# A change to a kernel

A Trainium2 kernel in raw Bass. Each change is traced through the code before it is run; then its result is given, and at the end why.

## The inputs

From the reference program:

~~~python
D_MODEL = 1024
BATCH = 1
SEQ = 256
DEPTH = 2
GRID_W = 64
CTX_LEN = 256
HEAD_DIM = 64
ATTN_SCALE = HEAD_DIM ** -0.5
BLOCK = 128
N_MIX_HEADS = D_MODEL // HEAD_DIM
A_HEADS = N_MIX_HEADS // 2
A_KV_HEADS = A_HEADS // 4
A_WINDOW = 128
B_HEADS = N_MIX_HEADS - A_HEADS
NA_KH_MAX = 8
NA_KW = 16
NA_QCOLS = 16
NA_KCOLS = 32
C_HEADS = D_MODEL // (2 * HEAD_DIM)
C_VDIM = 2 * HEAD_DIM
ROPE_THETA = 10000.0
ROPE_AXIS_DIM = HEAD_DIM // 2
FF_DIM = 256 * math.ceil(8 * D_MODEL / (3 * 256))
N_EXPERTS = 8
TOP_K = 2
EXPERT_FF = 7 * D_MODEL // 2
LN_EPS = 1e-5
N_EVEN = (DEPTH + 1) // 2
N_ODD = DEPTH // 2
DN_ALPHA = (2 * DEPTH) ** 0.25
DN_BETA = (8 * DEPTH) ** -0.25
MASK_VALUE = -1e30
A_Q = A_HEADS * HEAD_DIM
A_KV = A_KV_HEADS * HEAD_DIM
B_W = B_HEADS * HEAD_DIM
AB_SPLITS = [A_Q, A_Q + A_KV, A_Q + 2 * A_KV, A_Q + 2 * A_KV + B_W, A_Q + 2 * A_KV + 2 * B_W]
AB_IN = A_Q + 2 * A_KV + 3 * B_W
AB_OUT = A_Q + B_W
C_QK = C_HEADS * 2 * HEAD_DIM
~~~

The reference program's inputs, by name, type and shape:

~~~text
x: float32 [1, 256, 1024]
c: float32 [1, 1024]
ctx: float32 [1, 256, 1024]
c_ctx: float32 [1024]
w_mod: float32 [2, 1024, 6144]
b_mod: float32 [2, 6144]
ln_g: float32 [2, 2, 1024]
ln_b: float32 [2, 2, 1024]
w_in_ab: float32 [1, 1024, 2304]
w_out_ab: float32 [1, 1024, 1024]
sink_a: float32 [1, 8]
rpb_b: float32 [1, 8, 15, 31]
w_in_c: float32 [1, 1024, 3072]
w_out_c: float32 [1, 1024, 1024]
lam_c: float32 [1, 4, 64]
subln_c: float32 [1, 128]
w_ffn_up: float32 [1, 1024, 5632]
w_ffn_down: float32 [1, 2816, 1024]
w_router: float32 [1, 1024, 8]
w_exp_up: float32 [1, 8, 1024, 7168]
w_exp_down: float32 [1, 8, 3584, 1024]
~~~

## The kernel

This version passes the check below. Parts that the changes do not touch are left out, as marked.

~~~python
import math
from contextlib import ExitStack
import numpy as np
import concourse.bass as bass
from concourse import mybir
F32 = mybir.dt.float32
F32R = mybir.dt.float32r
U32 = mybir.dt.uint32
I32 = mybir.dt.int32
ALU = mybir.AluOpType
ACT = mybir.ActivationFunctionType
AX = mybir.AxisListType
P = 128
D = 1024
KT = D // P
SEQ = 256
CTX = 256
BLK = 4
TOK = BLK * P
DEPTH = 2
# ... lines 21 to 31 left out
FT = FF // P
DU = 1 + (FT - 2) // 4
# ... lines 34 to 37 left out
ALPHA = (2 * DEPTH) ** 0.25
SCALE = HD ** -0.5
# ... lines 40 to 56 stand in the diff
PARTS = SEQ // LANE
NC = NE * PARTS
# ... lines 59 to 63 left out
def shape_constants():
    cn = np.zeros((P, C_ALL), np.float32)
# ... lines 66 to 83 left out
    half = HD // 2
    inv = np.float32(10000.0) ** (-np.arange(0, half, 2, dtype=np.float32) / np.float32(half))
    ar = (t // GRID_W).astype(np.float32)[:, None] * inv
    ac = (t % GRID_W).astype(np.float32)[:, None] * inv
    ang = np.concatenate([ar, ar, ac, ac], -1).astype(np.float32)
# ... lines 89 to 96 stand in the diff
    cm = np.zeros((P, CM_ALL), np.float32)
    cm[:, M_TRI:M_TRI + P] = np.triu(np.ones((P, P), np.float32), 1)
    cm[:, M_IOTA:M_IOTA + BIG] = np.arange(BIG, dtype=np.float32)
    cm[:, M_I32:M_I32 + P] = np.arange(P) % LANE
    cm[:, M_ONE:M_ONE + P] = 1.0
    cm[:, M_SUM:M_SUM + LANE] = np.tile(np.eye(LANE, dtype=np.float32), (P // LANE, 1))
# ... lines 103 to 116 left out
def trunk(nc, x, ctx_in, vecs, consts, item_consts, w_mod, ln_g, ln_b, w_in_ab, w_out_ab, sink_a, rpb, w_in_c,
          w_out_c, lam_c, subln, w_up, w_down, w_router, w_eup, w_edown, out):
    ctx = ExitStack()
    with ctx:
# ... lines 121 to 125 left out
        K = 1024
# ... lines 127 to 129 left out
        ROWS_AT = sb("ROWS_AT", [P, KT, TOK], F32, 32 * K)
# ... lines 131 to 133 left out
        CN = sb("CN", [P, C_ALL], F32, 112 * K)
# ... lines 135 to 137 left out
        VT = sb("VT", [P, 160], F32, o); o += 640
        ST = sb("ST", [P, KT, LANE], F32, o); o += 1024
        MODC = sb("MODC", [P, DEPTH, 48, 2], F32, o); o += 768
# ... lines 141 to 148 left out
        ROWS_PRE = sb("ROWS_PRE", [P, 2, 512], F32, R0 + 58 * K)
# ... lines 150 to 156 left out
        S = sb("S", [P, 2, 4, 512], F32, R0 + 58 * K)
# ... lines 158 to 202 left out
        BACKR = sb("BACKR", [P, 5, 2 * P], F32R, 112 * K + 512)
# ... lines 204 to 258 left out
        GW = SM[:, 224:240].rearrange("p (b e) -> p b e", b=2)
        SLOTW = lambda n: SM[:, 368 + n:369 + n]
# ... lines 261 to 270 stand in the diff
        def move_chunk(w, n0, kh):
            chunks.append(("m", w[kh * 512:(kh + 1) * 512, n0:n0 + 512].rearrange("(k p) n -> p k n", p=P)))
        wi = w_in_ab[0]
        for n0 in (0, 256, 512, 768, 1024, 1280, 1536):
            stat_chunk(wi, n0)
        move_chunk(wi, 1792, 0)
        move_chunk(wi, 1792, 1)
        C_OUT0 = len(chunks)
# ... lines 279 to 285 left out
        C_DN = len(chunks)
        units = [(nh, u, 2 if u == 0 else 4, 0 if u == 0 else 4 * u - 2) for nh in range(2) for u in range(DU)]
# ... lines 288 to 303 left out
        m_next = 0
        for part in (("mod", 0), ("mod", 1), ("mod", 2), ("weight", 0), ("mod", 3), ("weight", 1),
                     ("mod", 4), ("mod", 5), ("mod", 6), ("mod", 7)):
            loads.append(part)
# ... lines 308 to 322 stand in the diff
            return RAW[:, pos[kind, c] % RING, :]
        def landed(kind, c):
            if (kind, c) in early:
                return s_early[c], 16
            return s_landed[pos[kind, c] % RING], 16 * (pos[kind, c] // RING + 1)
        def kview(kind, t):
            k = {"s": 8, "m": 4, "h": 2}[kind]
            return t[:, 0:CW // 2 if kind == "h" else CW].rearrange("p (k n) -> p k n", k=k)
# ... lines 331 to 340 left out
        s_modused = sem("mod_chunk_used")
# ... lines 342 to 348 left out
        s_modrow = sem("mod_row_copied")
        s_modcol = sem("mod_columns_in_psum")
        s_modc = sem("mod_columns_ready")
# ... lines 352 to 456 left out
        s_lam = sem("lambda_exp_input")
        s_lame = sem("lambda_exp_done")
# ... lines 459 to 465 stand in the diff
        def n_keys(l, b):
            return CTX if l == 0 and b < 2 else TOK
        def pts_before(gi):
            return 4 * gi if gi <= NG0 else 4 * NG0 + 2 * (gi - NG0)
# ... lines 470 to 596 left out
        def _(sp):
            sp.dma_start(VR[:, :], vecs[0:112, :]).then_inc(s_const, 16)
            sp.dma_start(VRN[:, :], vecs[112:160, :]).then_inc(s_const, 16)
            sp.dma_start(CN[:, :], consts).then_inc(s_const, 16)
            def load_tokens(half):
                cols = slice(half * 512, (half + 1) * 512)
                for b in range(2):
                    sp.dma_start(X[:, b, cols], ctx_in[0, b * P:(b + 1) * P, cols]).then_inc(s_x[half], 16)
# ... lines 605 to 612 stand in the diff
                    before, cb = order_of[pos[what, c] - RING]
                    sp.wait_ge(s_lo if before == "weight" else s_modused, cb + 1)
                if what == "mod":
                    load_mod(c)
                else:
                    kind, src = chunks[c]
                    sp.dma_start(kview(kind, raw(what, c)), src).then_inc(landed(what, c)[0], 16)
                if (what, c) == ("weight", 1):
                    load_tokens(1)
            sp.wait_ge(s_lo, C_MOE)
            sp.wait_ge(s_tab, 1)
            def load_experts(i, phase):
                e = {}
                for q, (who, what, st, h) in enumerate(order):
# ... lines 627 to 631 left out
                    if q >= MRING or not isinstance(i, int):
                        sp.wait_ge(*chunk_used(q - MRING, i))
# ... lines 634 to 637 left out
                    sp.dma_start(expert_raw(q), src.rearrange("e p n -> p (e n)")).then_inc(s_mland[q % MRING], 16)
# ... lines 639 to 644 left out
            sp.wait_ge(*chunk_used(2 - MRING, last_i + 1))
            sp.dma_start(LNR3[:, 0, :], ln_g[1, 1].partition_broadcast(P)).then_inc(s_lnr3, 16)
            sp.dma_start(LNR3[:, 1, :], ln_b[1, 1].partition_broadcast(P)).then_inc(s_lnr3, 16)
            for n, (b, half) in enumerate(((2, 0), (2, 1), (3, 0), (3, 1))):
                cols = slice(half * 512, (half + 1) * 512)
                sp.wait_ge(s_fin, n + 1)
                sp.dma_start(out[0, (b - 2) * P:(b - 1) * P, cols], X[:, b, cols]).then_inc(s_out, 16)
            sp.wait_ge(s_out, 64)
        @block.gpsimd
        def _(gp):
            gp.memset(ZP[:, :], 0.0).then_inc(s_zp, 1)
            gp.memset(ZERO[:, :], 0.0).then_inc(s_zero, 1)
            gp.memset(ST[:, :, 2:LANE], 0.0).then_inc(s_stz, 1)
            gp.dma_start(SINK[:, :], sink_a[0].partition_broadcast(P)).then_inc(s_small, 16)
            gp.dma_start(LAMP[:, :], lam_c[0].rearrange("a b -> (a b)").partition_broadcast(P)).then_inc(s_small, 16)
            gp.dma_start(SUBC[:, :], subln[0].rearrange("(p o) -> p o", o=1)).then_inc(s_small, 16)
            gp.wait_ge(s_zp, 1)
            for h in range(B_HEADS):
# ... lines 663 to 669 stand in the diff
            fb = fbias.rearrange("(h r) c z -> r h (c z)", h=B_HEADS)
            for r in range(ROWS):
# ... lines 672 to 677 left out
            for p in range(3):
                if p % 2 == 0:
                    gp.wait_ge(s_otr, 16 if p == 0 else 20)
                else:
                    gp.wait_ge(s_ln, ln_before[p])
                gp.dma_start(LNR[:, 0, :], ln_g[p // 2, p % 2].partition_broadcast(P)).then_inc(s_lnr, 16)
                gp.dma_start(LNR[:, 1, :], ln_b[p // 2, p % 2].partition_broadcast(P)).then_inc(s_lnr, 16)
                if p == 2:
                    gp.dma_start(CM[:, :], item_consts).then_inc(s_cm, 16)
                    gp.memset(WR[:, :, :], 0.0).then_inc(s_wz, 1)
                    gp.wait_ge(s_wz, 1)
                    gp.dma_start(WR[:, :, 0:NE], w_router[0].rearrange("(k p) e -> p k e", p=P)).then_inc(s_wr, 16)
            for b in (2, 3):
                xb = X[:, b, :]
                gp.wait_ge(s_lnr, 96)
                gp.wait_ge(s_xh, ln_before[2] + b - 1)
                gp.wait_ge(s_hps, h_before[3] + 2 * (b - 1))
                gp.tensor_tensor(xb, xb, LNR[:, 0, :], ALU.mult).then_inc(s_gpx, 1)
                gp.wait_ge(s_gpx, b - 1)
                gp.tensor_tensor(xb, xb, LNR[:, 1, :], ALU.add).then_inc(s_ln, 1)
            gp.wait_ge(s_sel, 1)
            for part in range(4):
                gp.memset(ACC[part][:, :], 0.0).then_inc(s_ini, 1)
        @block.tensor
        def _(pe):
            mm = nc.tensor.matmul
            def mm3(ps, ah, al, bh, bl, start, stop):
                mm(ps, ah, bh, start=start, stop=False)
                mm(ps, ah, bl, start=False, stop=False)
                return mm(ps, al, bh, start=False, stop=stop)
# ... lines 708 to 726 stand in the diff
                    pe.wait_ge(s_x[dt // 4], 64)
                    if dt >= 6:
# ... lines 729 to 733 left out
            def first_half(t, w, j, ks):
                for k in ks:
                    if t == 0:
                        pe.wait_ge(s_hr, k + 1)
                    cols = slice(j * P, (j + 1) * P)
                    mm3(PS[:, tile_bank(0, t), :], kview("s", WH[:, w, :])[:, k, cols], kview("s", WL[:, w, :])[:, k, cols],
                        HH[:, k, :], HL[:, k, :], k == 0, False)
# ... lines 741 to 770 stand in the diff
                pe.wait_ge(s_ln, ln_before[h])
                for dt in range(KT):
# ... lines 773 to 786 left out
            def h_halves():
                for n, b in enumerate(ln_blocks(0)):
# ... lines 789 to 794 left out
                    for dt in range(KT):
                        bank, at = half_place(1, turn, dt)
                        last = nc.tensor.transpose(PS[:, bank, at + j * P:at + (j + 1) * P],
                                                   X[:, b, dt * P:(dt + 1) * P], ident)
                        if j == 1:
                            last.then_inc(s_hps, 1)
# ... lines 801 to 808 stand in the diff
                    last = nc.tensor.transpose(PS[:, bank, at + n * P:at + (n + 1) * P],
                                               X[:, ln_blocks(1)[n], dt * P:(dt + 1) * P], ident)
                    if n == 1:
                        last.then_inc(s_hps, 1)
            def turn_context(part):
# ... lines 814 to 818 left out
                for dt in range(4 * part, 4 * part + 4):
                    bank, at = half_place(2, 1, dt)
# ... lines 821 to 824 left out
            def early_pair(ps, h, w, q, toks):
# ... lines 826 to 828 left out
                for j in range(2):
                    cols = slice(j * P, (j + 1) * P)
# ... lines 831 to 839 left out
            def gates(p):
                l, seg = p // 2, 2 if p % 2 == 0 else 5
# ... lines 842 to 929 left out
            def attention0():
# ... lines 931 to 966 left out
                scores(1, *gs[1], range(4))
# ... lines 968 to 983 stand in the diff
                        scores(i + 2, *gs[i + 2], (2, 3))
                    weigh(i, b, g, 0)
                    weigh(i, b, g, 1)
            def attention1():
# ... lines 988 to 1008 left out
                def weigh(i):
# ... lines 1010 to 1012 left out
                    pe.wait_ge(s_otr, NG0)
# ... lines 1014 to 1020 left out
                def turn_block(q):
                    pe.wait_ge(s_ob, q + 1)
                    pe.wait_ge(s_exp, 4 * (NG0 + NG1))
# ... lines 1024 to 1030 left out
                for i in range(NG1):
                    turn(i)
                    if i + 2 < NG1:
                        scores(i + 2)
# ... lines 1035 to 1048 stand in the diff
                        pe.wait_ge(s_gate, 4 if l == 0 else 10)
                    for kh in range(2):
                        w = split_ready(c)
                        for b in ln_blocks(2 * l):
                            if l == 1 and nh == 0:
                                pe.wait_ge(s_otr, NG0 + 2 * (b - 2) + kh + 1)
# ... lines 1055 to 1064 left out
            def ffn():
# ... lines 1066 to 1091 left out
                for i, (nh, u, nk, k0) in enumerate(units):
                    w = split_ready(c)
# ... lines 1094 to 1100 stand in the diff
                        for k in range(nk):
                            last = mm3(PS[:, y_bank(1, nh, b), :], down_hi(i)[:, k, tk], down_lo(i)[:, k, tk],
                                       kview(kind, WH[:, w, :])[:, k, :], kview(kind, WL[:, w, :])[:, k, :],
                                       u == 0 and k == 0, u == DU - 1 and k == nk - 1)
                        if u == DU - 1:
                            last.then_inc(s_dn, 1)
                        if (nh, u) == (1, DU - 1) and n >= 2:
                            turn_latents(n - 2)
                    if u < DU - 1:
                        last.then_inc(s_dn, 1)
# ... lines 1111 to 1136 stand in the diff
                for k in (0, 4, 1, 5, 2, 6, 3, 7):
                    if k < 4:
# ... lines 1139 to 1162 left out
                mm(PS[:, 2, 8:16], one, MASKS[:, 0, :], start=False, stop=True).then_inc(s_rk, 1)
                pe.wait_ge(s_pr, 1)
                mm(PS[0:NC, 3, 16:24], one[0:NC, 0:NC], CMPR, start=True, stop=True).then_inc(s_nd, 1)
                pe.wait_ge(s_pp, 1)
                mm(PS[0:NC, 3, 24:25], tri[0:NC, 0:NC], PRES, start=True, stop=True).then_inc(s_ix, 1)
# ... lines 1168 to 1195 left out
            def scatter_split(bank, b, n, start):
                hi = YAH[:, n, :] if n < 2 else YSH[:, n - 2, :]
                lo = YLO[:, n, :] if n < 4 else YLX[:, :]
                at = BACKR[:, n, b * P:(b + 1) * P]
# ... lines 1200 to 1214 left out
            def experts():
# ... lines 1216 to 1224 left out
                def phases(i):
                    first = isinstance(i, int)
# ... lines 1227 to 1436 left out
        def _(act):
            fn = nc.scalar.activation
            done = [0]
            def split(upto):
                for c in range(done[0], min(upto, C_MOE)):
                    act.wait_ge(*landed("weight", c))
                    if c >= 2:
                        act.wait_ge(*used[c - 2])
                    fn(WH[:, c % 2, 0:width(c)], raw("weight", c)[:, 0:width(c)], ACT.Copy).then_inc(s_hi, 1)
                    done[0] = c + 1
# ... lines 1447 to 1455 stand in the diff
                    act.wait_ge(s_hps, dt + 1)
                    fn(F[:, dt, :], PS[:, token_bank(dt), :], ACT.Copy).then_inc(s_xt, 1)
            def modulate_first(half):
                act.wait_ge(s_xt, 4 * half + 4)
                act.wait_ge(s_modc, half + 1)
                for dt in (4 * half + 2, 4 * half + 3):
                    for s, lo in ((1, 0), (0, CTX)):
                        last = fn(F[:, dt, lo:lo + 256], F[:, dt, lo:lo + 256], ACT.Identity,
# ... lines 1464 to 1481 stand in the diff
                        if h == 3 and s == 1:
                            continue
                        last = fn(F[:, dt, lo:lo + 256], PS[:, dt % 4, lo:lo + 256], ACT.Identity,
                                  bias=MODC[:, l, seg * 8 + dt, s:s + 1],
                                  scale=MODC[:, l, (seg + 1) * 8 + dt, s:s + 1])
                    last.then_inc(s_hf, 1)
            def h_router():
                act.wait_ge(s_modf, 1)
                act.wait_ge(s_hps, h_before[3] + 3)
                for dt in range(4):
                    fn(F[:, dt, CTX:TOK].rearrange("p (b q) -> p b q", b=2), PS[:, 0:2, dt * P:(dt + 1) * P],
                       ACT.Identity, bias=MODF[:, 0, dt:dt + 1], scale=MODF[:, 1, dt:dt + 1]).then_inc(s_hf, 1)
            def project(l):
                t = 0 if l == 0 else NT0
                for c, tiles in projection(l):
# ... lines 1497 to 1499 left out
                    for cols, dst in tiles:
# ... lines 1501 to 1507 left out
                        else:
                            fn(dst, PS[:, tile_bank(l, t), cols], ACT.Copy).then_inc(s_qdr, 1)
# ... lines 1510 to 1512 left out
            def attention0():
# ... lines 1514 to 1524 left out
                def block_hi(i):
                    b, g = gs[i]
                    act.wait_ge(s_ops, 2 * i + 2)
                    fn(HH[:, 2 * g:2 * g + 2, b * P:(b + 1) * P],
                       PS[:, 4 + i % 2, 0:256].rearrange("p (j q) -> p j q", j=2), ACT.Copy).then_inc(s_oth, 1)
# ... lines 1530 to 1534 left out
                for i, (b, g) in enumerate(gs):
# ... lines 1536 to 1540 left out
                    for j in range(4):
                        n = 4 * i + j
                        act.wait_ge(s_ptp, n + 1)
# ... lines 1544 to 1551 stand in the diff
                    gi = NG0 + i
                    for j in range(4):
                        act.wait_ge(s_nm, NG0 + 4 * i + j + 1)
                        fn(S[:, gi % 2, j, :], PS[:, S1_BANKS[j], :], ACT.Exp, bias=NM(gi)[:, j:j + 1],
                           scale=SCALE, accum_out=SU(gi)[:, j:j + 1]).then_inc(s_exp, 1)
                def turned(i):
                    for j in range(2):
                        n = pts_before(NG0 + i) + j
                        act.wait_ge(s_ptp, n + 1)
                        fn(PT[:, n % 2, :], PS[:, 2 + n % 2, :], ACT.Copy).then_inc(s_ptc, 1)
                def squares(i):
                    q, g = i // 4, i % 4
                    act.wait_ge(s_osb, i + 1)
                    for h in range(2):
                        at = 2 * g + h
                        fn(TQ[:, :], osb1(q)[:, at * P:(at + 1) * P], ACT.Square,
                           accum_out=SS(q)[:, at:at + 1]).then_inc(s_sqa, 1)
# ... lines 1569 to 1614 left out
            def modulate(h, turn, dts):
                l, seg = h // 2, 3 * (h % 2)
                half, toks = half_tokens(h, turn)
                for dt in dts:
                    act.wait_ge(s_hps, h_before[h] + turn * KT + min(dt // 2 * 2 + 2, KT))
                    bank, at = half_place(h, turn, dt)
                    fn(F[:, dt, toks], PS[:, bank, at:at + CTX], ACT.Identity,
                       bias=MODC[:, l, seg * 8 + dt, 1 - half:2 - half],
# ... lines 1623 to 1664 left out
            def product_hi(i):
                nh, u, nk, k0 = units[i]
                if i >= 2:
                    act.wait_ge(*used[C_DN + i - 2])
                act.wait_ge(s_mul, min(k0 + nk, FT))
                fn(down_hi(i)[:, 0:nk, :], GT[:, k0:k0 + nk, :], ACT.Copy).then_inc(s_gh, 1)
# ... lines 1671 to 1682 left out
                    for i in range(2):
                        product_hi(i)
# ... lines 1685 to 1695 stand in the diff
            root_table()
            norm_latents()
# ... lines 1698 to 1700 left out
            fn(LSUM[:, :], PS[:, 4, 0:SEQ], ACT.Copy).then_inc(s_ll, 1)
# ... lines 1702 to 1705 left out
            def gathered(i, dt):
                act.wait_ge(s_gat, i * KT + (dt + 1))
                ps = PS[:, 7 if dt % 2 == 0 else 1, 0:SLOTS]
                shift, scale = MODC[:, 1, 24 + dt, 0:1], MODC[:, 1, 32 + dt, 0:1]
                fn(FE[:, dt, :], ps[:, 0:BIG], ACT.Identity, bias=shift, scale=scale)
                fn(FS[:, dt, :], ps[:, BIG:SLOTS], ACT.Identity, bias=shift, scale=scale).then_inc(s_gev, 1)
            def gathered_hi(i, kh):
                act.wait_ge(s_gev, i * KT + 4 * (kh + 1))
                half = slice(4 * kh, 4 * kh + 4)
                fn(HE[:, half, :], FE[:, half, :], ACT.Copy).then_inc(s_heh, 1)
            def out_one(j, nh, i):
                if j == "big":
                    act.wait_ge(s_bused, i * BPI + (4 * NST + (nh + 1) * NST))
                    for s in range(2):
                        fn(YA[:, s, :], PS[:, 2 * nh + s, :], ACT.Copy).then_inc(s_y, 1)
                else:
                    act.wait_ge(*small_used(j, "d", NST - 1, nh, i))
                    fn(YS[:, j, :], PS[:, 4 + j, :], ACT.Copy).then_inc(s_y, 1)
            def out_first_half(j, i):
                act.wait_ge(s_back01, 1)
                if j == "big":
                    act.wait_ge(s_bused, i * BPI + 5 * NST)
                    for s in range(2):
                        fn(YAH[:, s, :], PS[:, s, :], ACT.Identity, bias=SM[:, 373:374], scale=SLOTW(s)).then_inc(s_y, 1)
# ... lines 1730 to 1745 left out
            for kh in range(2):
                for dt in (4 * kh, 4 * kh + 1):
                    act.wait_ge(s_gat, 4 * kh + 2)
                    fn(FE[:, dt, :], PS[:, dt // 2, dt % 2 * BIG:(dt % 2 + 1) * BIG], ACT.Identity,
                       bias=MODC[:, 1, 24 + dt, 0:1], scale=MODC[:, 1, 32 + dt, 0:1]).then_inc(s_gev, 2)
# ... lines 1751 to 1856 left out
        def _(dve):
# ... lines 1858 to 1874 left out
            v.tensor_copy(VT[:, :], PS[:, 7, 0:160]).then_inc(s_vtc, 1)
            dve.wait_ge(s_vtc, 1)
            for l in range(DEPTH):
# ... lines 1878 to 1898 stand in the diff
                    if j < 2:
                        for s, lo in ((1, 0), (0, CTX)):
                            last = v.tensor_scalar(F[:, dt, lo:lo + 256], F[:, dt, lo:lo + 256], MODC[:, 0, 8 + dt, s:s + 1],
                                                   MODC[:, 0, dt, s:s + 1], ALU.mult, ALU.add)
                        link(last)
                    else:
                        dve.wait_ge(s_hf, 4 * half + 2 * (j - 1))
                    link(v.tensor_copy(HH[:, dt, :], F[:, dt, :]))
# ... lines 1907 to 1918 stand in the diff
            dve.wait_ge(s_small, 48)
# ... lines 1920 to 1945 left out
            def spread(p, b):
# ... lines 1947 to 1950 left out
                v.tensor_tensor(xb, xb, LNR[:, 1, :], ALU.add).then_inc(s_ln, 1)
# ... lines 1952 to 1962 left out
            def attention0():
# ... lines 1964 to 1966 left out
                def front(gi, b, g):
                    nk = n_keys(0, b)
                    two = b >= 2
                    for j in range(4):
# ... lines 1971 to 1975 left out
                        if two:
                            add = CN[:, C_MA + (b - 2) * SEQ:C_MA + (b - 1) * SEQ] if g < 2 else \
# ... lines 1978 to 2024 left out
                link(v.tensor_scalar(LAM, LAM, -LAM_INIT, None, ALU.add))
                for i, (b, g) in enumerate(gs):
# ... lines 2027 to 2039 stand in the diff
                def front(i):
                    gi = NG0 + i
# ... lines 2042 to 2059 left out
                def back(i):
                    gi, g = NG0 + i, i % 4
                    dve.wait_ge(s_ops, 2 * NG0 + i + 1)
                    r = RI(gi).rearrange("p (h i) -> p h i", i=2)
                    v.tensor_tensor(osb1(i // 4)[:, g * 256:(g + 1) * 256].rearrange("p (h d) -> p h d", h=2),
                                    PS[:, 4 + i % 2, 0:256].rearrange("p (h d) -> p h d", h=2),
                                    r[:, :, 0:1].to_broadcast([P, 2, P]), ALU.mult).then_inc(s_osb, 1)
                def mean_squares(q):
                    dve.wait_ge(s_sqa, 8 * (q + 1))
                    v.tensor_scalar(SS(q), SS(q), 1.0 / P, EPS, ALU.mult, ALU.add).then_inc(s_ssq, 1)
# ... lines 2070 to 2234 left out
            product_lo(1)
            for i in range(len(units)):
# ... lines 2237 to 2252 stand in the diff
            v.memset(SM[:, 244:245], 0.0).then_inc(s_blo, BPI)
            v.memset(SM[:, 245:246], 0.0).then_inc(s_y, 10)
# ... lines 2255 to 2264 left out
            v.tensor_tensor(MASKS, OH[:, :, 0, :], OH[:, :, 1, :], ALU.add).then_inc(s_rm, 1)
            dve.wait_ge(s_rm, 1)
            parts = lambda m: m.rearrange("p b (e t) -> p b e t", t=PARTS)
            v.tensor_copy(parts(MASKP), MASKS.unsqueeze(3).to_broadcast([P, 2, NE, PARTS])).then_inc(s_rm, 1)
# ... lines 2269 to 2351 left out
            def first_half_lo(n, i):
                dve.wait_ge(s_y, i * 10 + 10 + (3, 4, 1, 2, 5)[n])
                ps = PS[:, n, :] if n < 2 else PS[:, 2 + n, :]
# ... lines 2355 to 2362 left out
            def last_sums(i):
# ... lines 2364 to 2384 left out
                for n in range(2):
# ... lines 2386 to 2389 left out
                    for h in range(2):
                        cols = slice(h * 512, (h + 1) * 512)
# ... lines 2392 to 2416 left out
            def phases(i):
                first = isinstance(i, int)
# ... lines 2419 to 2509 left out
INPUTS = ["x", "ctx", "vecs", "consts", "item_consts", "w_mod", "ln_g", "ln_b", "w_in_ab", "w_out_ab", "sink_a", "rpb_b",
          "w_in_c", "w_out_c", "lam_c", "subln_c", "w_ffn_up", "w_ffn_down", "w_router", "w_exp_up", "w_exp_down"]
# ... lines 2512 to 2517 stand in the diff
    given = {k: np.ascontiguousarray(v) for k, v in inputs.items()}
    given["vecs"] = np.concatenate([given["b_mod"].reshape(-1, P), given["c"].reshape(-1, P),
# ... lines 2520 to 2526 stand in the diff
    given["item_consts"] = item_constants()
    nc = bacc.Bacc("TRN2", target_bir_lowering=False, num_devices=1)
# ... lines 2529 to 2536 left out
~~~

## The check

Each version is built for the chip and then run in the instruction-level simulator with its race detector on. The run must end, and the outputs must be finite and agree with the reference within bounds. A version can fail by a data race, a semaphore race, a deadlock, NaN or inf, wrong values, a read of memory that it has not written, or a refusal by the build. The simulator fills memory that was never written with NaN and refuses most reads of bytes that still belong to an earlier tile.

## Change 1, to the kernel above

~~~diff
--- before.py
+++ after.py
@@ -40,17 +40,18 @@
 MASK = -1e30 / SCALE
 LAM_INIT = 0.8 - 0.6 * math.exp(-0.3)
 CW = 2048
-NB_MOD = 6 * D // 512
-N_MOD = NB_MOD * 2
-MOD_PRE, MOD_ATT, MOD_DOWN = 4, 13, (5, 2)
+MOD_UNITS = 12
+MQ = 4
+MOD_PRE, MOD_ATT, MOD_DOWN = 2, 7, 2
+MOD_LAST = MOD_PRE + MOD_ATT + MOD_DOWN
 LANE = 32
 RING = 4
 MRING = 8
 DR = 2 * ROWS - 1
 DC = 2 * NKW - 1
 ZL = 2 * GRID_W - 1
-C_ID, C_ROT, C_MA, C_MB, C_COS, C_SIN, C_IOTA, C_ADD = 0, 128, 256, 768, 832, 1088, 1344, 1352
-C_ALL = 1354
+C_ID, C_ROT, C_MA, C_MB, C_COS, C_SIN, C_IOTA = 0, 128, 256, 768, 832, 1088, 1344
+C_ALL = 1352
 NS = 3
 BIG = 2 * P
 SLOTS = BIG + NS * LANE
@@ -89,8 +90,6 @@
     ang = np.concatenate([ang, ang], -1).T
     cn[:, C_COS:C_COS + SEQ] = np.cos(ang)
     cn[:, C_SIN:C_SIN + SEQ] = np.sin(ang)
-    for j in range(0, P, LANE):
-        cn[j:j + 2, C_ADD:C_ADD + 2] = np.eye(2, dtype=np.float32)
     cn[:, C_IOTA:C_IOTA + 8] = np.arange(8, dtype=np.float32)
     return cn
 def item_constants():
@@ -261,10 +260,22 @@
         PS = ctx.enter_context(nc.psum_tensor("PS", [P, 8, 512], F32))
         fbias = nc.dram_tensor("bias_rows", [B_HEADS * DR, GRID_W, ZL], F32, kind="Internal").ap()
         ident = CN[:, C_ID:C_ID + P]
-        def mod_row(n):
-            if n < MOD_PRE:
-                return ROWS_PRE[:, n % 2, :].rearrange("p (j q) -> p j q", j=4)
-            return ROWS_AT[:, n % 2 * 4:n % 2 * 4 + 4, TOK - P:TOK]
+        def mod_row(u):
+            if u < MOD_PRE:
+                return ROWS_PRE[:, u, 0:256].rearrange("p (h q) -> p h q", h=2)
+            return ROWS_AT[:, 4 + u % 2 * 2:6 + u % 2 * 2, TOK - P:TOK]
+        def mod_place(u):
+            if u < MOD_PRE:
+                return 6 + u, 0
+            if u < MOD_PRE + MOD_ATT:
+                return 7, 0
+            return (u % 2, 0) if u < MOD_LAST else (4, 0)
+        def column_place(u):
+            if u < MOD_PRE:
+                return 2 + u, 0
+            if u < MOD_PRE + MOD_ATT:
+                return 6, 0
+            return (2 + u % 2, 0) if u < MOD_LAST else (6, 0)
         chunks = []
         def stat_chunk(w, n0):
             chunks.append(("s", w[:, n0:n0 + 256].rearrange("(k p) n -> p k n", p=P)))
@@ -308,15 +319,13 @@
             m_next += part[0] == "mod"
         for c in range(2, C_MOE):
             loads.append(("weight", c))
-            rows_here = {C_OUT0: MOD_ATT, C_DN + DU + 2: 1, C_DN + DU + 3: 1}.get(c, int(C_DN < c <= C_DN + MOD_DOWN[0]))
-            for _ in range(2 * rows_here):
+            chunks_here = {C_OUT0: MQ * MOD_ATT, C_DN + DU + 2: 2, C_DN + DU + 3: 2}
+            for _ in range(chunks_here.get(c, 2 * (C_DN < c <= C_DN + 2 * MOD_DOWN))):
                 loads.append(("mod", m_next))
                 m_next += 1
-        assert m_next == DEPTH * N_MOD
+        assert m_next == MOD_UNITS * MQ
         early = [("weight", 0), ("weight", 1)]
         pos = {key: i for i, key in enumerate(key for key in loads if key not in early)}
-        def mod_block(n):
-            return (0, 2, 1, 3)[n] if n < MOD_PRE else n % NB_MOD
         def raw(kind, c):
             if (kind, c) in early:
                 return RAWF[:, c, :]
@@ -459,7 +468,7 @@
         s_dve = sem("vector_chain")
         groups = [[(b, g) for b in range(4) for g in range(4)], [(b, g) for b in (2, 3) for g in range(4)]]
         NG0 = len(groups[0])
-        assert MOD_ATT <= NG0 - 3 and MOD_PRE + MOD_ATT + sum(MOD_DOWN) == DEPTH * NB_MOD
+        assert 2 * MOD_ATT <= NG0 - 2 and MOD_LAST + 1 == MOD_UNITS
         g_base = [0, NG0]
         pt_base = [0, 4 * NG0]
         NPT = 4 * NG0 + 2 * len(groups[1])
@@ -605,8 +614,7 @@
                     sp.dma_start(X[:, 2 + b, cols], x[0, b * P:(b + 1) * P, cols]).then_inc(s_x[half], 16)
             load_tokens(0)
             def load_mod(m):
-                l, nb, kh = m // N_MOD, mod_block(m // 2), m % 2
-                sp.dma_start(raw("mod", m), w_mod[l, nb, kh]).then_inc(landed("mod", m)[0], 16)
+                sp.dma_start(raw("mod", m), w_mod[m // MQ, m % MQ]).then_inc(landed("mod", m)[0], 16)
             order_of = {v: k for k, v in pos.items()}
             for what, c in loads:
                 if (what, c) not in early and pos[what, c] >= RING:
@@ -663,7 +671,7 @@
                 gp.dma_start(ZP[h * DR:(h + 1) * DR, GRID_W - NKW:GRID_W - NKW + DC],
                              rpb[0, h, KH_MAX - ROWS:KH_MAX - ROWS + DR]).then_inc(s_zpl, 16)
             gp.wait_ge(s_zpl, 16 * B_HEADS)
-            gp.wait_ge(s_modused, 2 * MOD_PRE)
+            gp.wait_ge(s_modused, MQ * MOD_PRE)
             rows = ZP[:, 0:ZL]
             gp.dma_start(fbias, rows.unsqueeze(1).to_broadcast([B_HEADS * DR, GRID_W, ZL])).then_inc(s_fb, 16)
             gp.wait_ge(s_fb, 16)
@@ -708,19 +716,23 @@
             pe.wait_ge(s_const, 48)
             nc.tensor.transpose(PS[:, 7, 0:112], VR[:, :], CN[0:112, C_ID:C_ID + 112])
             nc.tensor.transpose(PS[:, 7, 112:160], VRN[:, :], CN[0:48, C_ID:C_ID + 48]).then_inc(s_vt, 1)
-            def mod_columns(n, bank):
-                pe.wait_ge(s_modrow, n + 1)
-                for j in range(4):
-                    at = (mod_block(n) * 4 + j) * 2
-                    last = mm(PS[:, bank, at:at + 2], mod_row(n)[:, j, :], CN[:, C_ADD:C_ADD + 2],
-                              start=True, stop=True)
-                return last
-            def mod_half(n, kh, bank):
-                pe.wait_ge(*landed("mod", 2 * n + kh))
-                w = kview("m", raw("mod", 2 * n + kh))
-                for k in range(4):
-                    last = mm(PS[k * LANE:(k + 1) * LANE, bank, :], ST[:, kh * 4 + k, :], w[:, k, :],
-                              start=(kh == 0), stop=(kh == 1))
+            def mod_columns(u):
+                pe.wait_ge(s_modrow, u + 1)
+                bank, at = column_place(u)
+                for h in range(2):
+                    last = nc.tensor.transpose(PS[:, bank, at + h * P:at + (h + 1) * P], mod_row(u)[:, h, :], ident)
+                last.then_inc(s_modcol, 1)
+            def mod_chunk(m):
+                u, q = divmod(m, MQ)
+                bank, at = mod_place(u)
+                if q == 0 and MOD_PRE < u < MOD_PRE + MOD_ATT:
+                    pe.wait_ge(s_modrow, u)
+                pe.wait_ge(*landed("mod", m))
+                w = raw("mod", m).rearrange("p (k j n) -> p k j n", k=2, j=4)
+                for k in range(2):
+                    for j in range(4):
+                        last = mm(PS[j * LANE:(j + 1) * LANE, bank, at:at + 256], ST[:, 2 * q + k, :], w[:, k, j, :],
+                                  start=(q == 0 and k == 0), stop=(q == MQ - 1 and k == 1))
                 last.then_inc(s_modused, 1)
             def turn_tokens(dts):
                 for dt in dts:
@@ -741,30 +753,24 @@
             pe.wait_ge(s_silu, 2)
             pe.wait_ge(s_stz, 1)
             turn_tokens(range(0, 4))
-            mod_half(0, 0, 6)
-            mod_half(0, 1, 6)
-            mod_half(1, 0, 7)
-            mod_columns(0, 2)
-            mod_half(1, 1, 7)
-            mod_columns(1, 2).then_inc(s_modcol, 1)
+            for m in range(MQ):
+                mod_chunk(m)
+            mod_columns(0)
             pe.wait_ge(s_lo, 1)
             first_half(0, 0, 0, range(0, 2))
-            pe.wait_ge(s_modrow, 1)
-            mod_half(2, 0, 6)
+            mod_chunk(MQ)
             first_half(0, 0, 0, range(2, 4))
-            mod_half(2, 1, 6)
+            mod_chunk(MQ + 1)
             pe.wait_ge(s_modc, 1)
             turn_tokens(range(4, 6))
             first_half(1, 0, 1, range(0, 4))
             turn_tokens(range(6, KT))
-            pe.wait_ge(s_modrow, 2)
-            mod_half(3, 0, 7)
-            mod_half(3, 1, 7)
+            mod_chunk(MQ + 2)
+            mod_chunk(MQ + 3)
             pe.wait_ge(s_lo, 2)
             first_half(2, 1, 0, range(0, 4))
             pe.wait_ge(s_xt, KT)
-            mod_columns(2, 3)
-            mod_columns(3, 3).then_inc(s_modcol, 1)
+            mod_columns(1)
             first_half(3, 1, 1, range(0, 4))
             def h_phase(h):
                 bs = ln_blocks(h) if h == 3 else (0, 1, 2, 3)
@@ -801,8 +807,8 @@
             def turn_latents(n):
                 if n == 0:
                     pe.wait_ge(s_yread, y_read[1] + 4)
-                    pe.wait_ge(s_modrow, DEPTH * NB_MOD)
-                    pe.wait_ge(s_modc, 4 + MOD_ATT)
+                    pe.wait_ge(s_modrow, MOD_UNITS)
+                    pe.wait_ge(s_modc, MOD_UNITS)
                 pe.wait_ge(s_xh, ln_before[1] + n + 1)
                 for dt in range(KT):
                     bank, at = half_place(2, 0, dt)
@@ -968,16 +974,15 @@
                 for i, (b, g) in enumerate(gs):
                     if i + 2 < len(gs):
                         scores(i + 2, *gs[i + 2], (0, 1))
-                    if 1 <= i <= MOD_ATT:
-                        if i >= 2:
-                            pe.wait_ge(s_modc, i + 1)
-                        mod_columns(MOD_PRE + i - 1, 6).then_inc(s_modcol, 1)
-                    if i < MOD_ATT:
-                        mod_half(MOD_PRE + i, 0, 7)
+                    if i % 2 == 0 and 2 <= i <= 2 * MOD_ATT:
+                        u = MOD_PRE + i // 2 - 1
+                        pe.wait_ge(s_modc, u)
+                        mod_columns(u)
+                    if i < 2 * MOD_ATT:
+                        mod_chunk(MQ * MOD_PRE + 2 * i)
+                        mod_chunk(MQ * MOD_PRE + 2 * i + 1)
                     turn(i, b, g, 0)
                     turn(i, b, g, 1)
-                    if i < MOD_ATT:
-                        mod_half(MOD_PRE + i, 1, 7)
                     turn(i, b, g, 2)
                     turn(i, b, g, 3)
                     if i + 2 < len(gs):
@@ -1035,14 +1040,14 @@
                     weigh(i)
                 turn_block(0)
                 pe.wait_ge(s_osb, NG1)
-                pe.wait_ge(s_modc, 4 + MOD_ATT)
+                pe.wait_ge(s_modc, MOD_UNITS)
                 gates(2)
                 turn_block(1)
             def project_out(l):
                 c = C_OUT0 if l == 0 else C_OUT1
                 if l == 0:
                     pe.wait_ge(s_otr, NG0)
-                    pe.wait_ge(s_modc, 2 + MOD_ATT)
+                    pe.wait_ge(s_modc, MOD_PRE + MOD_ATT)
                     gates(0)
                 for nh in range(2):
                     if nh == 1:
@@ -1094,7 +1099,7 @@
                     pe.wait_ge(s_gl, i + 1)
                     if i == DU:
                         pe.wait_ge(s_gate, 8)
-                        pe.wait_ge(s_modc, 3 + MOD_ATT)
+                        pe.wait_ge(s_modc, MOD_LAST)
                     kind = chunks[c][0]
                     for n, b in enumerate(ln_blocks(1)):
                         tk = slice(b * P, (b + 1) * P)
@@ -1111,26 +1116,18 @@
                     if i == 0:
                         pe.wait_ge(s_mul, FT)
                         gates(1)
-                    if 1 <= i <= MOD_DOWN[0]:
-                        n = MOD_PRE + MOD_ATT + i - 1
+                    if 1 <= i <= 2 * MOD_DOWN:
                         pe.wait_ge(s_gate, 8)
-                        if i >= 3:
-                            pe.wait_ge(s_modrow, n - 1)
-                        for kh in range(2):
-                            mod_half(n, kh, i % 2)
-                        if i >= 2:
-                            mod_columns(n - 1, 2)
-                        if i == MOD_DOWN[0]:
-                            mod_columns(n, 2).then_inc(s_modcol, 1)
-                    if DU + 2 <= i < DU + 2 + MOD_DOWN[1]:
-                        n = DEPTH * NB_MOD - MOD_DOWN[1] + i - DU - 2
+                        for n in range(2):
+                            mod_chunk(MQ * (MOD_PRE + MOD_ATT) + 2 * (i - 1) + n)
+                    if i in (3, 5):
+                        mod_columns(MOD_PRE + MOD_ATT + i // 2 - 1)
+                    if i in (DU + 2, DU + 3):
                         pe.wait_ge(s_yread, y_read[1] + 3)
-                        for kh in range(2):
-                            mod_half(n, kh, 4 + n % 2)
-                    if DU + 3 <= i < DU + 3 + MOD_DOWN[1]:
-                        last = mod_columns(DEPTH * NB_MOD - MOD_DOWN[1] + i - DU - 3, 6)
-                        if i == DU + 2 + MOD_DOWN[1]:
-                            last.then_inc(s_modcol, 1)
+                        for n in range(2):
+                            mod_chunk(MQ * MOD_LAST + 2 * (i - DU - 2) + n)
+                    if i == DU + 4:
+                        mod_columns(MOD_LAST)
                     c += 1
             def router():
                 pe.wait_ge(s_wr, 16)
@@ -1447,9 +1444,10 @@
             act.wait_ge(s_vtc, 1)
             for s in range(2):
                 fn(ST[:, :, s], VT[:, 96 + 8 * s:104 + 8 * s], ACT.Silu).then_inc(s_silu, 1)
-            def mod_row_out(n, bank):
-                act.wait_ge(s_modused, 2 * n + 2)
-                fn(mod_row(n), PS[:, bank, :].rearrange("p (j q) -> p j q", j=4), ACT.Copy)\
+            def mod_row_out(u):
+                bank, at = mod_place(u)
+                act.wait_ge(s_modused, MQ * u + MQ)
+                fn(mod_row(u), PS[:, bank, at:at + 256].rearrange("p (h q) -> p h q", h=2), ACT.Copy)\
                     .then_inc(s_modrow, 1)
             def tokens_out(dts):
                 for dt in dts:
@@ -1464,18 +1462,16 @@
                                   bias=MODC[:, 0, dt, s:s + 1], scale=MODC[:, 0, 8 + dt, s:s + 1])
                     last.then_inc(s_hf, 2)
             tokens_out(range(0, 4))
-            mod_row_out(0, 6)
             split(1)
-            mod_row_out(1, 7)
+            mod_row_out(0)
             modulate_first(0)
             split(2)
-            mod_row_out(2, 6)
             tokens_out(range(4, KT))
-            mod_row_out(3, 7)
+            mod_row_out(1)
             modulate_first(1)
             def h_phase(h):
                 l, seg = h // 2, 3 * (h % 2)
-                act.wait_ge(s_modc, 4 + MOD_ATT)
+                act.wait_ge(s_modc, MOD_UNITS)
                 for dt in range(KT):
                     act.wait_ge(s_hps, h_before[h] + dt + 1)
                     for s, lo in ((1, 0), (0, CTX)):
@@ -1544,8 +1540,8 @@
                         if i >= 1 and j % 2 == 0:
                             act.wait_ge(s_ops, 2 * (i - 1) + j // 2 + 1)
                         fn(PT0[:, j, 0:nk], PS[:, 2 + n % 2, 0:nk], ACT.Copy).then_inc(s_ptc, 1)
-                    if i < MOD_ATT:
-                        mod_row_out(MOD_PRE + i, 7)
+                    if i % 2 == 1 and i < 2 * MOD_ATT:
+                        mod_row_out(MOD_PRE + i // 2)
                     block_hi(i)
             def attention1():
                 def exps(i):
@@ -1685,11 +1681,10 @@
             for i in range(len(units)):
                 if i == 0:
                     gates(1)
-                if 1 <= i <= MOD_DOWN[0]:
-                    mod_row_out(MOD_PRE + MOD_ATT + i - 1, i % 2)
-                if DU + 2 <= i < DU + 2 + MOD_DOWN[1]:
-                    n = DEPTH * NB_MOD - MOD_DOWN[1] + i - DU - 2
-                    mod_row_out(n, 4 + n % 2)
+                if i in (2, 4):
+                    mod_row_out(MOD_PRE + MOD_ATT + i // 2 - 1)
+                if i == DU + 3:
+                    mod_row_out(MOD_LAST)
                 split(min(C_DN + i + 3, C_IN1 + 1))
                 if i + 2 < len(units):
                     product_hi(i + 2)
@@ -1878,21 +1873,19 @@
                 for seg in (1, 4):
                     at = VT[:, l * 48 + seg * 8:l * 48 + seg * 8 + 8]
                     link(v.tensor_scalar(at, at, 1.0, None, ALU.add))
-            mod_batches = [0]
-            def mod_columns(n0, n1, bank):
-                mod_batches[0] += 1
-                dve.wait_ge(s_modcol, mod_batches[0])
-                l, nb = divmod(n0, NB_MOD)
-                nb, ne = nb * 4, (nb + n1 - n0) * 4
-                ps = PS[:, bank, nb * 2:ne * 2].rearrange("p (n s) -> p n s", s=2)
-                v.tensor_tensor(MODC[:, l, nb:ne, :], ps, VT[:, l * 48 + nb:l * 48 + ne].unsqueeze(2)
-                                .to_broadcast([P, ne - nb, 2]), ALU.add).then_inc(s_modc, 1)
-            def first_columns(half, bank):
-                mod_batches[0] += 1
-                dve.wait_ge(s_modcol, mod_batches[0])
-                pick = lambda t, s: t.rearrange("p (g a k s) -> p g a k s", g=2, a=2, s=s)[:, :, half, :, :]
-                v.tensor_tensor(pick(MODC[:, 0, 0:16, :].rearrange("p n s -> p (n s)"), 2), pick(PS[:, bank, 0:32], 2),
-                                pick(VT[:, 0:16], 1).to_broadcast([P, 2, 4, 2]), ALU.add).then_inc(s_modc, 1)
+            def mod_columns(u):
+                dve.wait_ge(s_modcol, u + 1)
+                bank, at = column_place(u)
+                ps = PS[:, bank, at:at + 256].rearrange("p (h j q) -> p h j q", h=2, j=4)[:, :, :, 0:2]
+                if u < MOD_PRE:
+                    cols = MODC[:, 0, 0:16, :].rearrange("p (h u j) s -> p h u j s", h=2, u=2)[:, :, u, :, :]
+                    bias = VT[:, 0:16].rearrange("p (h u j) -> p h u j", h=2, u=2)[:, :, u, :]
+                else:
+                    l, seg = divmod(u, 6)
+                    cols = MODC[:, l, seg * 8:seg * 8 + 8, :].rearrange("p (h j) s -> p h j s", h=2)
+                    at = l * 48 + seg * 8
+                    bias = VT[:, at:at + 8].rearrange("p (h j) -> p h j", h=2)
+                v.tensor_tensor(cols, ps, bias.unsqueeze(3).to_broadcast([P, 2, 4, 2]), ALU.add).then_inc(s_modc, 1)
             def first_split(half):
                 for j in range(4):
                     dt = 4 * half + j
@@ -1907,12 +1900,12 @@
                     v.tensor_tensor(HL[:, dt, :], F[:, dt, :], HH[:, dt, :].bitcast(F32),
                                     ALU.subtract).then_inc(s_hr, 1)
             split(1)
-            first_columns(0, 2)
+            mod_columns(0)
             dve.wait_ge(s_modc, 1)
             dve.wait_ge(s_xt, 4)
             first_split(0)
             split(2)
-            first_columns(1, 3)
+            mod_columns(1)
             dve.wait_ge(s_modc, 2)
             dve.wait_ge(s_xt, KT)
             first_split(1)
@@ -2027,13 +2020,12 @@
                     if i + 1 < len(gs):
                         front(i + 1, *gs[i + 1])
                     normalise(i)
-                    if 1 <= i <= MOD_ATT:
-                        n = MOD_PRE + i - 1
-                        mod_columns(n, n + 1, 6)
+                    if i % 2 == 0 and 2 <= i <= 2 * MOD_ATT:
+                        mod_columns(MOD_PRE + i // 2 - 1)
                     if i >= 1:
                         block_lo(i - 1)
                 block_lo(NG0 - 1)
-                dve.wait_ge(s_modc, 2 + MOD_ATT)
+                dve.wait_ge(s_modc, MOD_PRE + MOD_ATT)
                 fold(0, 3, 0)
                 fold(1, 0, 1).then_inc(s_fold, 1)
             def attention1():
@@ -2237,16 +2229,14 @@
                 split(min(C_DN + i + 3, C_IN1 + 1))
                 if i + 2 < len(units):
                     product_lo(i + 2)
-                if i == MOD_DOWN[0] - 1:
-                    n = MOD_PRE + MOD_ATT
-                    mod_columns(n, n + MOD_DOWN[0], 2)
+                if i in (4, 5):
+                    mod_columns(MOD_PRE + MOD_ATT + i - 4)
                 if i == DU:
                     dve.wait_ge(s_ln, 4)
                     residual(1, 0)
                 if i == DU + 3:
-                    n = DEPTH * NB_MOD
-                    mod_columns(n - MOD_DOWN[1], n, 6)
-                    dve.wait_ge(s_modc, 3 + MOD_ATT)
+                    mod_columns(MOD_LAST)
+                    dve.wait_ge(s_modc, MOD_LAST)
                     fold_router()
             norm_latents()
             mixer(1)
@@ -2512,6 +2502,11 @@
 def in_chunks(w, axes):
     w = w.transpose(axes)
     return np.ascontiguousarray(w).reshape(*w.shape[:-2], CW)
+def mod_chunks(w):
+    w = w.reshape(DEPTH, MQ, 2, P, 6, 2, 4, P)
+    first = w[0, :, :, :, 0:2].swapaxes(3, 4)
+    units = np.concatenate([first, w[0, :, :, :, 2:6], w[1]], axis=3)
+    return np.ascontiguousarray(units.transpose(3, 0, 2, 1, 5, 4, 6)).reshape(MOD_UNITS, MQ, P, CW)
 def kernel(**inputs):
     import concourse.bacc as bacc
     from concourse.bass_utils import run_bass_kernel_spmd
@@ -2520,7 +2515,7 @@
                                     given["c_ctx"].reshape(-1, P)]
                                    + [given[n][l, j].reshape(-1, P) for l, j in ((0, 0), (0, 1), (1, 0))
                                       for n in ("ln_g", "ln_b")], axis=0)
-    given["w_mod"] = in_chunks(given["w_mod"].reshape(DEPTH, 2, 4, P, NB_MOD, 512), (0, 4, 1, 3, 2, 5))
+    given["w_mod"] = mod_chunks(given["w_mod"])
     given["w_exp_up"] = in_chunks(given["w_exp_up"].reshape(NE, 2, 4, P, 2, EFF // 512, 512), (0, 4, 5, 1, 3, 2, 6))
     given["w_exp_down"] = in_chunks(given["w_exp_down"].reshape(NE, EFF // 512, 4, P, 2, 512), (0, 4, 1, 3, 2, 5))
     given["consts"] = shape_constants()
~~~

### Trace

1. Hunks in order.
- Constants: MOD_UNITS=12, MQ=4, MOD_PRE/ATT/DOWN=2/7/2, MOD_LAST=11; C_ADD is dropped, C_ALL=1352.
- mod_row, mod_place, column_place: ROWS_PRE[:,u,0:256], ROWS_AT k=4..7; banks 6/7, 7, 0/1, 4; column banks 2/3, 6, 2/3, 6.
- loads: 8 + 28 + 8 + 4 mod chunks; load_mod uses the new index.
- gp: s_modused wait MQ*MOD_PRE.
- PE: mod_columns becomes transposes, mod_chunk accumulates over 4 chunks; prologue, attention0, ffn and the s_modc/s_modrow thresholds change.
- ACT: mod_row_out and its call sites.
- DVE: one mod_columns; call sites in prologue, attention0, ffn.
- Host: mod_chunks.

2. Counts. FF=256*ceil(8192/768)=2816, FT=22, DU=6, so units run 0..11. Chunks: 8+28+2*4+4=48=12*4. The assert gives 14<=14 and 12==12. The gp wait is 8 before and after. s_modc now ends at 12 (was 17); each changed threshold maps over: 2+13→9, 3+13→11, 4+13→12.

3. Host layout. w is (l,q,k,p,seg,h,j,n). `first` swaps seg and h, so unit 0 is half 0 of segments 0 and 1, with h as segment. The transpose gives (u,q,p,k,j,h,n): 2*4*256=2048. PE reads "p (k j n)" with n=(h,128) and `ST[:, 2 * q + k, :]`, contraction row (2q+k)*128+p. PS[j*32+s, h*128+c] is then column h*512+j*128+c. After the transpose, partition c, column h*128+j*32+s, which is DVE's "(h j q)" with 0:2. For u<2 the MODC index is h*8+u*4+j, i.e. segment h, tile 4u+j; the bias matches. Units 2..5 are divmod→(0,2..5), 6..11→(1,0..5). The indices agree throughout.

4. Four groups in one bank: do the start flags clear each other? j selects partitions 32j..32j+31, different quadrants. The Trainium skill, PSUM — Partial Sum Buffer, states that groups in different quadrants of one bank are independent. The group stays open over 4 chunks: in the prologue unit 1 holds bank 7 while `first_half` and `turn_tokens` run; the bodies of tile_bank and token_bank are left out. The transposes read mod_row(u), all 128 partitions written by mod_row_out from PSUM columns 0:256, which the matmuls wrote in full.

5. Prologue. Unit 0, bank 6: ACT waits s_modused>=4, PE mod_columns(0) waits s_modrow>=1, DVE waits s_modcol>=1. ACT's `split(1)` now precedes mod_row_out(0) and needs only weight 0, an early load outside the ring: no cycle. mod chunks 4..7 wait s_modused 1..4 in SP, met by unit 0. Bank 7's first mod chunk is mod_chunk(4): DVE's copy to VT is ordered by s_vtc→ACT→s_silu, which PE waits. `pe.wait_ge(s_lo, 1)` precedes it. Unit 1: ACT tokens_out(4..7), then mod_row_out(1) at s_modused>=8; PE waits s_xt 8 and s_modrow 2, writes bank 3; DVE reads at s_modcol 2. Ordered.

6. attention0. Trip i<14 runs chunks 8+2i, 9+2i: unit 2 at i=0,1; unit 8 at i=12,13. ACT copies unit 2+i//2 at odd i, waiting 4u+4: i=1 needs 12, reached at PE trip 1. Bank 7 reuse: `pe.wait_ge(s_modrow, u)` for u=3..8. Bank 6: PE at i=2,…,14 has u=2..8, `pe.wait_ge(s_modc, u)` means DVE finished reading u-1. ROWS_AT slot of u is rewritten by u+2 after s_modused>=4u+12; matmuls complete in program order (the Trainium skill, TensorE: Matmul & The Clock Gate), and the transposes of u stand earlier. Liveness at i=2: PE needs ACT's mod_row_out in trip 1, which needs nothing on PE later than trip 1's turns. DVE's mod_columns at i=2 needs PE trip 2's early part, the same skew as before. No cycle seen.

7. ffn, first units. PE i=1,2 fills unit 9 in bank 9%2=1; i=3,4 unit 10 in bank 0, after s_gate 8. ACT copies at i=2 (s_modused 40) and i=4 (44). PE transposes u=9 at i=3 into bank 3 and u=10 at i=5 into bank 2.

8. Bank 3 is new here; the old code used only bank 2. Is it live? y_bank(1,nh,b) is left out. Four blocks accumulate in four banks per half; banks 0, 1, 2 are free in half 0, leaving 3..7. Late mod rows use banks 4, 5, 6 during half 1 after `s_yread, y_read[1] + 3`, so those belong to half 0's blocks. That fits 4..7 for half 0 and 0..3 for half 1, but the line itself is not printed. s_gate 8 is the same wait that frees the gate banks for i==DU. At i=6, `pe.wait_ge(s_modc, MOD_LAST)` orders DVE's reads of banks 3 and 2 before half 1 writes them.

9. Liveness in ffn. DVE at i=4 waits s_modcol 10 (PE trip 3); at i=5 s_modcol 11 (PE trip 5). PE trip 5 needs s_gl>=6, issued by DVE product_lo(5) at its i=3, and weight C_DN+5, split at i=3. ACT at i=4 waits s_modused 44 from PE trip 4, which needs product 4 and weight C_DN+4, issued at i=2. In SP two mod chunks follow each of C_DN+1..4. The sequence W1,m,m,W2,m,m with RING=4: W(c+1) waits the mod three places... four back: sequence W1 a b W2 c d W3 e f W4: W3 waits b used (PE trip 1), W4 waits d (PE trip 2). ACT's split(C_DN+i+3) at i=2 covers W4, after mod_row_out(9), which needs trip 2 anyway. Trip 2 needs product 2 and W2 from i=0. No cycle; the pattern equals the old one with one row fewer.

10. Last unit. PE i=8,9 fills bank 4, after s_yread +3. ACT copies at i=9 (s_modused 48). PE i=10 transposes into bank 6 after s_modrow 12. DVE at i=9 waits s_modcol 12: PE trip 10 needs s_gl>=11, from product_lo(10) at DVE i=8, and weight C_DN+10 from split(C_DN+11) at i=8. The old code signalled at the same trip, DU+4. ROWS_AT slot 6:8 was last read by u=9's transposes, earlier on PE than chunk 47.

11. `dve.wait_ge(s_modc, MOD_LAST)` then fold_router(), right after mod_columns(11). Does fold_router read unit 11 unordered? Unit 11 is layer 1 segment 5, the gate. The old wait, 16 of 17, likewise left out the last batch, blocks 22,23 = segment 5. The printed use of MODF is bias and scale, segments 3 and 4 = units 9, 10, covered by 11. The body is left out. Attention's folds wait 9, covering units through 8 = (1,2); `fold(0, 3, 0)` and `fold(1, 0, 1)` fall inside. The old count covered blocks to 16, (1, half of 2), so coverage only grew.

12. Semaphores. s_modcol has only PE increments, s_modrow only ACT, s_modc only DVE, s_modused only PE, all in unit order. Transposes are fp32 128×128 into 128 columns; DVE has one PSUM input. CN shrinks by 8 bytes.

13. Weighing. No fault follows from the printed lines. The riskiest new access is the transpose into bank 3 at ffn trip 3, closed before by `pe.wait_ge(s_gate, 8)` and after by `pe.wait_ge(s_modc, MOD_LAST)`, resting on the unprinted y_bank. The open group in bank 7 during the prologue ranks second. A pass is forecast.

Verdict before the run: it passes the check (chance of passing: 77 in 100).

### Result

The version passed the check. It also gave the right result on a Trainium2 chip.

## Why change 1 passed

A near version failed with a data race:

~~~text
PsumBankConflict: PSUM bank conflict (core 0): PE WRITE(PS) and the earlier Activation READ(PS) both use PSUM bank 0, partitions 0-31, and nothing orders them: the earlier instruction is Activation instruction #303 and engine PE is only synchronized with Activation instructions through #302.
Prior Instruction I-13640 : ACT Activation wait:S[mod_chunk_used]>=40 out=[dt.float32@ROWS_AT_52_set+3456:[[4096, 128], [512, 2], [1, 128]]] in=[dt.float32@PS_set+256:[[4096, 128], [1, 256]], 0, 1, 0] func=ActivationFunctionType.Copy  update:S[mod_row_copied]++1
[cut]
~~~

From that version to this one:

~~~diff
--- before.py
+++ after.py
@@ -269,6 +269,6 @@
                 return 6 + u, 0
             if u < MOD_PRE + MOD_ATT:
-                return 7, u % 2 * 256
-            return (0, u % 2 * 256) if u < MOD_LAST else (4, 0)
+                return 7, 0
+            return (u % 2, 0) if u < MOD_LAST else (4, 0)
         def column_place(u):
             if u < MOD_PRE:
@@ -276,5 +276,5 @@
             if u < MOD_PRE + MOD_ATT:
                 return 6, 0
-            return (2, u % 2 * 256) if u < MOD_LAST else (6, 0)
+            return (2 + u % 2, 0) if u < MOD_LAST else (6, 0)
         chunks = []
         def stat_chunk(w, n0):
@@ -726,4 +726,6 @@
                 u, q = divmod(m, MQ)
                 bank, at = mod_place(u)
+                if q == 0 and MOD_PRE < u < MOD_PRE + MOD_ATT:
+                    pe.wait_ge(s_modrow, u)
                 pe.wait_ge(*landed("mod", m))
                 w = raw("mod", m).rearrange("p (k j n) -> p k j n", k=2, j=4)
~~~

The tightest place is the ffn loop. ACT's `mod_row_out(9)` reads unit 9 from PSUM once `s_modused` reaches 40. PE's trip 3 issues `mod_chunk(40)` and `mod_chunk(41)` for unit 10 before `mod_columns(9)`, the first place that waits `s_modrow` 10. The read and those writes are unordered, so `(u % 2, 0)` in `mod_place` must keep them apart: unit 9 in bank 1, unit 10 in bank 0.

The near version returned `(0, u % 2 * 256)`: both units in bank 0, on disjoint columns. I-13640 is the unit 9 copy: `mod_chunk_used>=40`, source `PS_set+256`. The PE write is likely the `j=0` matmul of chunk 40, partitions 0-31.

The rule comes from the Trainium skill, PSUM — Partial Sum Buffer, which states that two engines on one bank and quadrant collide even at different addresses, and that the reader mostly gets wrong data. The message likewise names the conflict by bank and partitions.

`(2 + u % 2, 0)` in `column_place` does the same for DVE's read of unit 9 against PE's transpose of unit 10 at trip 5, which waits only `s_modrow`; that conflict was not run separately. Units 2 to 8 share bank 7 safely: `mod_columns(u)` waits `s_modrow, u + 1` before unit u+1's first chunk.

The trace in hindsight. One detail is false: step 8 lists banks 4, 5 and 6 for the late mod rows, but the changed code puts unit 11 in banks 4 and 6 only; bank 5 served the old code. Steps 5 to 10 carried the forecast. Step 7 recorded unit 9 in bank 1 and unit 10 in bank 0, but never asked whether ACT's read of unit 9 is ordered against chunk 40; it is not, and the separate banks alone close it. Step 13 therefore ranked other accesses as riskiest. Step 4 (`tile_bank`, `token_bank`), step 8 (`y_bank`, inferred) and step 11 (`fold_router`) rested on left-out lines. The pass settles that the checker finds no conflict on bank 3, bank 7 or the router fold, and the chip run gave the right result.

To carry over. When successive accumulation units are repacked in PSUM, check for each unit whether PE's first matmul of the next unit comes after a PE wait for the ACT or DVE read of the previous one; if it does not, add such a wait or put the two in different banks or quadrants, since disjoint columns of one bank and quadrant still collide.
